# A change to a kernel

A Trainium2 kernel in Tile for eight cores. Each change is traced through the code before it is run; then its result is given, and at the end why.

## The inputs

From the reference program:

~~~python
D_MODEL = 2048
BATCH = 1
SEQ = 256
DEPTH = 2
GRID_W = 64
CTX_LEN = 256
N_MIXERS = 2
MIXER_MLA = 0
MIXER_FOURIER = 1
N_MLA_LAYERS = (DEPTH + 1) // 2
N_FNO_LAYERS = DEPTH // 2
N_HEADS = 16
Q_LORA = 512
KV_LORA = 512
QK_NOPE = 128
QK_ROPE = 64
V_DIM = 128
ROPE_BASE = 10000.0
Q_BLOCK = 128
SM_SCALE = (QK_NOPE + QK_ROPE) ** -0.5
FNO_GROUPS = 8
FNO_GROUP_DIM = D_MODEL // FNO_GROUPS
D_FF = 5632
CONV_W = 3
NORM_EPS = 1e-6
N_MOD = 6
kernel_name = "hybrid_mla_fnet_convffn_dit"
_drawn_inputs = setup_float32
def setup_float32(seed: int = 0) -> dict:
    key = jax.random.key(0)
    ks = jax.random.split(key, 20)
    nrm = jax.random.normal
    f32 = jnp.float32
    D = D_MODEL
    return {
        "x": nrm(ks[0], (BATCH, SEQ, D), f32),
        "c": nrm(ks[1], (BATCH, D), f32),
        "ctx": nrm(ks[2], (BATCH, CTX_LEN, D), f32),
        "c_ctx": nrm(ks[3], (D,), f32),
        "ada_w": nrm(ks[4], (DEPTH, D, N_MOD * D), f32) * D ** -0.5,
        "ada_b": nrm(ks[5], (DEPTH, N_MOD * D), f32) * 0.02,
        "norm1_g": 1.0 + 0.02 * nrm(ks[6], (DEPTH, D), f32),
        "norm2_g": 1.0 + 0.02 * nrm(ks[7], (DEPTH, D), f32),
        "mla_w_dqkv": nrm(ks[8], (N_MLA_LAYERS, D, Q_LORA + KV_LORA + QK_ROPE), f32) * D ** -0.5,
        "mla_q_norm_g": 1.0 + 0.02 * nrm(ks[9], (N_MLA_LAYERS, Q_LORA), f32),
        "mla_kv_norm_g": 1.0 + 0.02 * nrm(ks[10], (N_MLA_LAYERS, KV_LORA), f32),
        "mla_w_uq": nrm(ks[11], (N_MLA_LAYERS, Q_LORA, N_HEADS * (QK_NOPE + QK_ROPE)), f32) * Q_LORA ** -0.5,
        "mla_w_ukv": nrm(ks[12], (N_MLA_LAYERS, KV_LORA, N_HEADS * (QK_NOPE + V_DIM)), f32) * KV_LORA ** -0.5,
        "mla_w_o": nrm(ks[13], (N_MLA_LAYERS, N_HEADS * V_DIM, D), f32) * (N_HEADS * V_DIM) ** -0.5,
        "fno_w": nrm(ks[14], (N_FNO_LAYERS, D, D), f32) * D ** -0.5,
        "ffn_w_up": nrm(ks[15], (DEPTH, D, 2 * D_FF), f32) * D ** -0.5,
        "ffn_conv_w": nrm(ks[16], (DEPTH, CONV_W, 2 * D_FF), f32) * CONV_W ** -0.5,
        "ffn_conv_b": nrm(ks[17], (DEPTH, 2 * D_FF), f32) * 0.02,
        "ffn_w_down": nrm(ks[18], (DEPTH, D_FF, D), f32) * D_FF ** -0.5,
        "final_norm_g": 1.0 + 0.02 * nrm(ks[19], (D,), f32),
    }
def setup_float32(seed=0):
    import zlib
    import numpy as np
    out = dict(_drawn_inputs(seed))
    spreads = {}
    factors = {'norm1_g': 6.941,
     'norm2_g': 2.841,
     'mla_q_norm_g': 8.0,
     'mla_kv_norm_g': 8.0,
     'ffn_conv_b': 3.589,
     'final_norm_g': 2.922}
    for name, (base, spread) in spreads.items():
        noise = np.random.default_rng([zlib.crc32(name.encode()), seed]).standard_normal(out[name].shape)
        drawn = base * np.exp(spread * noise) if base else spread * noise
        out[name] = __import__('jax').numpy.asarray(drawn.astype(out[name].dtype))
    for name, factor in factors.items():
        out[name] = (out[name] * factor).astype(out[name].dtype)
    return out
def setup_inputs():
    return {k: jnp.asarray(v).astype(jnp.bfloat16) for k, v in setup_float32(0).items()}
~~~

## The kernel

This version passes the check below. Parts that the changes do not touch are left out, as marked.

~~~python
import numpy as np
import ml_dtypes
import concourse.bass as bass
import concourse.tile as tile
from concourse import mybir
BF = mybir.dt.bfloat16
F32 = mybir.dt.float32
F16 = mybir.dt.float16
ALU = mybir.AluOpType
ACTF = mybir.ActivationFunctionType
AX = mybir.AxisListType
DEP = mybir.DependencyInfo(mybir.DependencyClass.Sync, mybir.DependencyReason.DATA)
G8 = [list(range(8))]
A8 = ("core_a", "core_b", "hbm")
D = 2048
EPS = 1e-6
DFF = 5632
FF = DFF // 8
# ... lines 19 to 34 left out
def _tables():
    n = np.arange(256)
    rows, cols = n // 64, n % 64
# ... lines 38 to 45 left out
    for base in (0, 32, 64, 96):
# ... lines 47 to 49 left out
    rotT = rot.T
    ident = np.eye(128)
    early = np.concatenate([ident, rotT], 1)
    trig = np.concatenate([cos, sin], 1)
    th = 2 * np.pi * ((n[:, None] * n[None, :]) % 256) / 256.0
    C, S = np.cos(th) / 16.0, np.sin(th) / 16.0
    cs_d = np.concatenate([C, S], 1).reshape(2, 128, 512).transpose(1, 0, 2).reshape(128, 1024)
    cs_n = np.concatenate([C, -S], 1).reshape(2, 128, 512).transpose(1, 0, 2).reshape(128, 1024)
    late = np.concatenate([cs_d, cs_n], 1)
    bf = ml_dtypes.bfloat16
    return early.astype(np.float32).astype(bf), trig.astype(np.float16), late.astype(np.float32).astype(bf)
class _K:
    def __init__(self, tc, ins, outs):
        self.tc, self.nc, self.ins, self.outs = tc, tc.nc, ins, outs
        self.loads = []
        self.ncoll = 0
    def load(self, out, in_):
# ... lines 67 to 71 left out
        for prev, m in reversed(self.loads):
            tot += m
            if tot > CAP:
                self.tc.add_manual_dep(i.ins, prev.ins.name, DEP, reason="window")
# ... lines 76 to 78 left out
    def coll(self, outs, sems):
        self.ncoll += 1
        return self.tc.collective(replica_groups=G8, shared_outs=outs, sems=sems)
    def run(self):
        tc, nc, ins = self.tc, self.nc, self.ins
        early_np, trig_np, late_np = _tables()
        early_d = nc.inline_tensor(early_np, name="early_tab")
        trig_d = nc.inline_tensor(trig_np, name="trig_tab")
        late_d = nc.inline_tensor(late_np, name="late_tab")
        import contextlib
        with contextlib.ExitStack() as st:
            P = lambda name, bufs=1: st.enter_context(tc.sbuf_pool(name=name, bufs=bufs))
            self.cp = P("const")
            self.wp = P("weights")
# ... lines 93 to 99 stand in the diff
        return self.psm.tile(list(shape), dt, name="smt", tag="smt", bufs=2)
    def rsq(self, out, in_, eps, lnk, name, shape):
        t = self.cp.tile(shape, F32, name=name)
        self.nc.scalar.activation(t[:], in_, ACTF.Ln, bias=eps)
        self.nc.scalar.activation(out[:], t[:], ACTF.Exp, scale=-0.5, bias=lnk)
    def body(self, early_d, trig_d, late_d):
        tc, nc, ins = self.tc, self.nc, self.ins
        cp, wp, tp = self.cp, self.wp, self.tp
# ... lines 108 to 138 stand in the diff
            src = ins["ada_w"][l, :, m * 2048 : (m + 1) * 2048][:, bass.ds(pid * 256, 256)]
            src = src.rearrange("(k p) n -> p k n", p=128)
            for q in range(4):
                self.load(w[:, q * 4 : q * 4 + 4, :], src[:, q * 4 : q * 4 + 4, :])
            ada[l, m] = w
        load_ada(0, 1)
        load_ada(0, 0)
        wdq = wp.tile([128, 2, 1152], BF, name="wdq")
# ... lines 147 to 150 left out
        wuq = wp.tile([128, 4, 384], BF, name="wuq")
# ... lines 152 to 155 left out
        wukv = wp.tile([128, 4, 512], BF, name="wukv")
        ksrc = ins["mla_w_ukv"].rearrange("o (t p) n -> p (o t) n", p=128)
        for q in range(2):
            self.load(wukv[:, q * 2 : q * 2 + 2, :], ksrc[:, q * 2 : q * 2 + 2, :])
        trig_o = T_([128, 2, 32], F16, "trig_o")
# ... lines 161 to 181 stand in the diff
        def load_upA(l):
            src = ins["ffn_w_up"][l]
            w = wp.tile([128, 16, 768], BF, name="upA", tag="upA", bufs=1)
            for q in range(8):
                for h in range(2):
                    s = src[q * 256 : (q + 1) * 256, h * DFF : (h + 1) * DFF][:, bass.ds(pid * FF, 384)]
                    self.load(w[:, q * 2 : q * 2 + 2, h * 384 : (h + 1) * 384], s.rearrange("(t p) n -> p t n", p=128))
            up[l, 0] = w
        def load_upB(l):
            src = ins["ffn_w_up"][l]
            w = wp.tile([128, 16, 640], BF, name="upB", tag="upB", bufs=1)
            for q in range(8):
                s = src[q * 256 : (q + 1) * 256, 0:DFF][:, bass.ds(pid * FF + 384, 320)]
                self.load(w[:, q * 2 : q * 2 + 2, 0:320], s.rearrange("(t p) n -> p t n", p=128))
                if q % 2:
                    sq = src[(q - 1) * 256 : (q + 1) * 256, DFF : 2 * DFF]
                    s = sq[:, bass.ds(pid * FF + 384, 256)]
                    self.load(w[:, q * 2 - 2 : q * 2 + 2, 384:640], s.rearrange("(t p) n -> p t n", p=128))
                    s = sq[:, bass.ds(pid * FF + 640, 64)]
                    self.load(w[:, q * 2 - 2 : q * 2 + 2, 320:384], s.rearrange("(t p) n -> p t n", p=128))
            up[l, 1] = w
        def load_dn(l):
            src = ins["ffn_w_down"][l]
            ws = []
            for jj in range(3):
                w = wp.tile([128, 2, 2048], BF, name="dnw", tag=f"dnw{jj}", bufs=1)
# ... lines 208 to 215 left out
        ones = T_([128, 128], BF, "ones")
        V.memset(ones[:], 1.0)
        epsD = T_([128, 4], F32, "epsD")
        V.memset(epsD[:, 3:4], float(np.log(512 ** 0.5)))
        V.memset(epsD[:, 1:2], 512 * EPS)
        mhalf = T_([128, 4], F32, "mhalf")
# ... lines 222 to 277 stand in the diff
        def gemv(l, m, both=False, out=None):
            w = ada[l, m]
            n = 2 if both else 1
            ps = self.sm([128, 2, 2])
# ... lines 282 to 293 left out
        def gvec(l, m, g, name, both=False, k=float(D) ** 0.5):
            o = mods[l, m]
            r = T_([128, 2, 2], F32, name)
            gs = T_([128, 2], F32, name + "s")
            V.tensor_scalar(gs[:], g, k, None, ALU.mult)
            for t in range(2):
# ... lines 300 to 419 stand in the diff
        t2 = tp.tile([128, 256], F32, name="t2", bufs=1)
        V.tensor_tensor(t1[:], qr[:], cosT, ALU.mult)
        V.tensor_tensor(t2[:], rot_ps[:], sinT, ALU.mult)
# ... lines 423 to 432 stand in the diff
        blocks = [(h, qt) for h in range(2) for qt in range(2)]
        pTs = [T_([128, 4, 256], BF, f"pTt{h}", f"pT{h}") for h in range(2)]
        pss, nms, ps_, dgs = {}, {}, {}, {}
        def scores(b):
            h, qt = b
# ... lines 438 to 442 left out
        def soft1(b):
            mx = tp.tile([128, 1], F32, name="mx", bufs=4)
            V.tensor_reduce(mx[:], pss[b][:], AX.X, ALU.max)
            nm = tp.tile([128, 1], F32, name="nm", bufs=4)
            V.tensor_scalar(nm[:], mx[:], -SM, None, ALU.mult)
            p = tp.tile([128, 512], BF, name="p", bufs=4)
            su = tp.tile([128, 1], F32, name="su", bufs=4)
            A.activation(p[:], pss[b][:], ACTF.Exp, bias=nm[:], scale=SM, accum_out=su[:])
            ps_[b], nms[b] = p, su
        def soft2(b):
            ri = tp.tile([128, 1], F32, name="ri", bufs=4)
            V.reciprocal(ri[:], nms[b][:])
            dg = tp.tile([128, 128], BF, name="dg", bufs=4)
            V.tensor_scalar(dg[:], ident, ri[:], None, ALU.mult)
            dgs[b] = dg
        def soft3(b):
            h, qt = b
            pt = self.mm([128, 4, 128])
            for kt in range(4):
                T.matmul(pt[:, kt, :], ps_[b][:, kt * 128 : (kt + 1) * 128], dgs[b][:], start=True, stop=True)
# ... lines 463 to 468 stand in the diff
                kt = kp * 2 + k2
# ... lines 470 to 491 stand in the diff
                A.copy(om[h][:], ops[:])
                inc = cc.remote_dma_broadcast_einops(oall[h][:], om[h][:], remote_sem=cc.sems[h],
                                                     repeat="R p f -> S p R f")
# ... lines 495 to 535 stand in the diff
                             start=t == 0, stop=t == 1)
            return ps
        def rstd_tok(view, name):
            tot = T_([128, 2], F32, name + "t")
            V.tensor_reduce(tot[:], view.rearrange("p r s -> p s r"), AX.X, ALU.add)
            r = T_([128, 2], F32, name)
            tote = T_([128, 2], F32, name + "e")
# ... lines 543 to 571 stand in the diff
                if t == 0:
                    ups[ct] = self.mm([128, 257])
                g, o = (0, (ct % 2) * 384 + (ct // 2) * 128) if ct < 6 else (1, (0, 384, 128, 512, 256)[ct - 6])
                for r in range(8):
                    T.matmul(ups[ct][:], up[l, g][:, 2 * r + t, o : o + 128], rcv[t][:, r, 0:257],
# ... lines 577 to 589 stand in the diff
                bb = tp.tile([128, 1], F32, name="bb", bufs=3)
                V.scalar_tensor_tensor(bb[:], ps[:, 256:257], csum[l][:, ct : ct + 1], cb_(l, ct), ALU.mult, ALU.add)
                a0 = tp.tile([128, 256], F32, name="a0", bufs=2)
                A.activation(a0[:], vt_[:, 1:257], ACTF.Identity, scale=cw_(l, 1, ct), bias=bb[:])
                a1 = tp.tile([128, 256], F32, name="a1", bufs=2)
# ... lines 595 to 609 left out
            with self.coll([y[:] for y in yr], 2) as cc:
                for t in range(2):
                    for s2 in range(4):
                        ps = self.mm([128, 2, 256])
                        for q in range(2):
                            s = s2 * 2 + q
                            f0 = s * 256 + t * 128
                            for j in range(6):
                                n = 128 if j < 5 else 64
                                T.matmul(ps[:, q, :], Wd[j // 2][0:n, j % 2, f0 : f0 + 128], act[0:n, j, :],
                                         start=j == 0, stop=j == 5)
# ... lines 621 to 628 stand in the diff
                ps = self.mm([128, 256])
                for r in range(8):
# ... lines 631 to 674 stand in the diff
            for t in range(2):
                ps = self.mm([128, 256])
                for s in range(2):
                    T.matmul(ps[:], ab[:, s, t * 128 : (t + 1) * 128], csn[:, s, 0:256], start=s == 0, stop=False)
                    T.matmul(ps[:], ab[:, s, 256 + t * 128 : 256 + (t + 1) * 128], csn[:, s, 256:512],
                             start=False, stop=False)
                for k in range(2):
                    T.matmul(ps[:, 0:1], csd[:, k, t * 128 : (t + 1) * 128], shf[:, k : k + 1],
                             start=False, stop=k == 1)
                A.copy(fm[t][:], ps[:])
                inc = cc.remote_dma_broadcast_einops(fall[t][:], fm[t][:], remote_sem=cc.sems[t],
# ... lines 686 to 707 stand in the diff
                tps = self.mm([128, 256], BF)
                for t in range(2):
                    T.transpose(tps[:, t * 128 : (t + 1) * 128], xg[:, t, s * 128 : (s + 1) * 128], ident)
                (A.copy if s else V.tensor_copy)(fp[s][:], tps[:])
                inc = cc.remote_dma_broadcast_einops(fr[s][:], fp[s][:], remote_sem=cc.sems[s], repeat="R p f -> S p R f")
            cc.wait_inc(cc.sems[2], i0, acquire=[fsr[:]])
            for s in range(2):
                cc.wait_inc(cc.sems[s], inc, acquire=[fr[s][:]])
# ... lines 716 to 728 left out
~~~

## The check

Each version is built for the chip and then run in the instruction-level simulator with its race detector on. The run must end, and the outputs must be finite and agree with the reference within bounds. A version can fail by a data race, a semaphore race, a deadlock, NaN or inf, wrong values, a read of memory that it has not written, or a refusal by the build. The simulator fills memory that was never written with NaN and refuses most reads of bytes that still belong to an earlier tile. Tile gives a tile its slot at its first write; tiles of one tag take their slots in the order in which the code first writes them, while other ready work may be reordered; a deadlock over slots is found when the kernel is built.

## Change 1, to the kernel above

~~~diff
--- before.py
+++ after.py
@@ -93,7 +93,9 @@
             self.tp = P("work", 2)
             self.psp = st.enter_context(tc.psum_pool(name="ps", bufs=6))
             self.psm = st.enter_context(tc.psum_pool(name="psm", bufs=1))
-            self.body(early_d, trig_d, late_d)
+            ET = mybir.EngineType
+            with tc.manual_schedule(engines={ET.PE, ET.Activation, ET.DVE, ET.Pool, ET.SP}):
+                self.body(early_d, trig_d, late_d)
     def mm(self, shape=(128, 512), dt=F32):
         return self.psp.tile(list(shape), dt, name="mm", tag="mm")
     def sm(self, shape, dt=F32):
@@ -108,31 +110,31 @@
         V, A, T, PL = nc.vector, nc.scalar, nc.tensor, nc.gpsimd
         T_ = lambda shape, dt, name, tag=None: cp.tile(list(shape), dt, name=name, tag=tag or name)
         pid = nc.sync.partition_id()
-        gpid = PL.partition_id()
+        xtok = T_([128, 2, 2, 256], BF, "xtok")
+        for g, nm in ((1, "x"), (0, "ctx")):
+            A.dma_start(out=xtok[:, g, :, :], in_=ins[nm].rearrange("o (s p) f -> p (o s) f", p=128))
         early = T_([128, 256], BF, "early")
         trig = T_([128, 512], F16, "trig")
-        A.dma_start(out=early[:], in_=early_d[:, :])
         ident, rotT = early[:, 0:128], early[:, 128:256]
         cosT, sinT = trig[:, 0:256], trig[:, 256:512]
+        PL.dma_start(out=early[:], in_=early_d[:, :])
         rc_ = T_([32, 128], BF, "rows_c")
         A.dma_start(out=rc_[0:16, :], in_=ins["c"].rearrange("o (k p) -> (o k) p", p=128))
         A.dma_start(out=rc_[16:32, :], in_=ins["c_ctx"].rearrange("(k p) -> k p", p=128))
-        xtok = T_([128, 2, 2, 256], BF, "xtok")
-        A.dma_start(out=xtok[:, 1, :, :], in_=ins["x"].rearrange("o (s p) f -> p (o s) f", p=128))
-        A.dma_start(out=xtok[:, 0, :, :], in_=ins["ctx"].rearrange("o (s p) f -> p (o s) f", p=128))
+        gpid = PL.partition_id()
         rows = T_([42, 128], BF, "rows")
+        adab = ins["ada_b"].rearrange("l (m f) -> (l m) f", f=2048)
+        for t in range(2):
+            PL.dma_start(out=rows[18 + 12 * t : 30 + 12 * t, :],
+                         in_=adab[:, t * 128 : t * 128 + 1920][:, bass.ds(gpid * 256, 128)])
         A.dma_start(out=rows[0:4, :], in_=ins["norm1_g"].rearrange("l (t p) -> (l t) p", p=128))
         A.dma_start(out=rows[4:8, :], in_=ins["norm2_g"].rearrange("l (t p) -> (l t) p", p=128))
         A.dma_start(out=rows[8:10, :], in_=ins["final_norm_g"].rearrange("(t p) -> t p", p=128))
         A.dma_start(out=rows[10:14, :], in_=ins["mla_q_norm_g"].rearrange("l (t p) -> (l t) p", p=128))
         A.dma_start(out=rows[14:18, :], in_=ins["mla_kv_norm_g"].rearrange("l (t p) -> (l t) p", p=128))
-        adab = ins["ada_b"].rearrange("l (m f) -> (l m) f", f=2048)
-        for t in range(2):
-            PL.dma_start(out=rows[18 + 12 * t : 30 + 12 * t, :],
-                         in_=adab[:, t * 128 : t * 128 + 1920][:, bass.ds(gpid * 256, 128)])
-        L1 = 448
-        pl = wp.tile([128, 8, L1], F16, name="pl1", tag="dnw0", bufs=1)
-        rc1 = wp.tile([128, 8, L1], F16, name="rc1", tag="dnw1", bufs=1)
+        pls = [wp.tile([128, 8, 192 + 64 * i], F16, name=f"pl{i}", tag=f"dnw{i}", bufs=1) for i in range(2)]
+        rc1 = [wp.tile([128, 8, 192 + 64 * i], F16, name=f"rc1{i}", tag="dnw2" if i else "late", bufs=1) for i in range(2)]
+        G = {}
         ada = {}
         def load_ada(l, m):
             w = wp.tile([128, 16, 256], BF, name="adaw", tag="adaw", bufs=3)
@@ -161,21 +163,11 @@
         nc.sync.dma_start(out=trig[:], in_=trig_d[:, :])
         for i in range(2):
             nc.sync.dma_start(out=trig_o[:, i, :], in_=trig_d[:, i * 256 : (i + 1) * 256][:, bass.ds(pid * 32, 32)])
-        cvr = T_([88, 128], BF, "cvr")
-        cw = ins["ffn_conv_w"].rearrange("l k n -> (l k) n")
-        cb = ins["ffn_conv_b"]
-        for (src, n, base, tb) in ((cw, 6, 0, 60), (cb, 2, 66, 86)):
-            for h in range(2):
-                for a in range(n):
-                    s = src[a : a + 1, h * DFF : (h + 1) * DFF][:, bass.ds(pid * FF, 640)]
-                    r0 = base + (h * n + a) * 5
-                    nc.sync.dma_start(out=cvr[r0 : r0 + 5, :], in_=s.rearrange("o (j p) -> (o j) p", p=128))
-                s = src[:, h * DFF : (h + 1) * DFF][:, bass.ds(pid * FF + 640, 64)]
-                nc.sync.dma_start(out=cvr[tb : tb + n, h * 64 : h * 64 + 64], in_=s)
         def load_col(w, src):
             for q in range(4):
                 self.load(w[:, q * 4 : q * 4 + 4, :], src[:, q * 4 : q * 4 + 4, :])
         load_ada(0, 2)
+        load_ada(0, 4)
         wo = wp.tile([128, 16, 256], BF, name="wo", tag="wo", bufs=1)
         load_col(wo, ins["mla_w_o"].rearrange("o (t p) n -> p (o t) n", p=128))
         up, dn = {}, {}
@@ -222,56 +214,34 @@
         V.memset(mhalf[:], -0.5)
         ones32 = T_([128, 128], F32, "ones32")
         PL.memset(ones32[:], 1.0)
+        qrz = {}
+        for h in range(2):
+            qrz[h] = T_([128, 256], F16, f"qrz{h}")
+            PL.memset(qrz[h][:], 0.0)
+        V.memset(epsD[:, 0:1], EPS)
+        dum = T_([128, 4], F32, "dum")
+        sst = T_([128, 4], F32, "sst")
+        xsq = T_([128, 4, 256], BF, "xsq", "pT0")
+        ssp = T_([128, 8], BF, "ssp")
+        ssx = T_([128, 8, 8], BF, "ssx")
+        for i in (2, 3, 0, 1):
+            A.activation(xsq[:, i, :], xtok[:, i // 2, i % 2, :], ACTF.Square, accum_out=sst[:, i : i + 1])
         cps = self.sm([128, 32], BF)
         T.transpose(cps[:], rc_[:, :], ident[0:32, 0:32])
         cs = T_([128, 16, 2], F16, "cs")
         A.activation(cs[:].rearrange("p k v -> p v k"), cps[:].rearrange("p (v k) -> p v k", v=2), ACTF.Silu)
-        dum = T_([128, 4], F32, "dum")
         A.activation(dum[:, 0:1], epsD[:, 1:2], ACTF.Ln)
         A.activation(dum[:, 1:2], epsD[:, 1:2], ACTF.Exp)
-        xT = T_([128, 2, 512], BF, "xT")
-        xps = self.mm([128, 2, 512], BF)
-        for g in range(2):
-            for s in range(2):
-                for t in range(2):
-                    T.transpose(xps[:, t, g * 256 + s * 128 : g * 256 + (s + 1) * 128],
-                                xtok[:, g, s, t * 128 : (t + 1) * 128], ident)
-        sst = T_([128, 4], F32, "sst")
-        xsq = T_([128, 4, 256], BF, "xsq", "pT0")
-        for i in range(4):
-            A.activation(xsq[:, i, :], xtok[:, i // 2, i % 2, :], ACTF.Square, accum_out=sst[:, i : i + 1])
-        ssp = T_([128, 8], BF, "ssp")
         V.tensor_copy(ssp[:, 0:4], sst[:])
         V.tensor_tensor(ssp[:, 4:8], sst[:], ssp[:, 0:4], ALU.subtract)
-        ssx = T_([128, 8, 8], BF, "ssx")
         with self.coll([ssx[:]], 1) as cc:
             inc = cc.remote_dma_broadcast_einops(ssx[:], ssp[:], remote_sem=cc.sems[0], repeat="R p f -> S p R f")
             cc.wait_inc(cc.sems[0], inc, acquire=[ssx[:]])
-        V.tensor_copy(xT[:], xps[:])
         vec = T_([128, 42], F32, "vec")
-        vps = self.sm([128, 42], BF)
-        T.transpose(vps[:], rows[:, :], ident[0:42, 0:42])
-        V.tensor_copy(vec[:], vps[:])
         n1g = lambda l: vec[:, 2 * l : 2 + 2 * l]
         n2g = lambda l: vec[:, 4 + 2 * l : 6 + 2 * l]
         adabv = vec[:, 18:42].rearrange("p (t l m) -> p l m t", t=2, l=2)
         gg = T_([128, 4, 3], F32, "gg")
-        for g in range(3):
-            base = 10 if g == 0 else 14
-            V.tensor_copy(gg[:, :, g], vec[:, base : base + 4])
-        sstot = T_([128, 4], F32, "sstot")
-        V.tensor_reduce(sstot[:], ssx[:].rearrange("p r (v s) -> p s r v", v=2), AX.XY, ALU.add)
-        V.tensor_scalar(sstot[:], sstot[:], 1.0 / D, EPS, ALU.mult, ALU.add)
-        r1t = T_([128, 4], F32, "r1t")
-        PL.tensor_tensor(r1t[:], sstot[:], mhalf[:], ALU.pow)
-        dg1 = T_([128, 4, 128], F32, "dg1", "x1")
-        for i in range(4):
-            V.tensor_scalar(dg1[:, i, :], ident, r1t[:, i : i + 1], None, ALU.mult)
-        r1p = self.mm()
-        T.matmul(r1p[:], ones32[:], dg1[:].rearrange("p s f -> p (s f)"), start=True, stop=True)
-        xr = T_([128, 2, 512], F16, "xr", "pT1")
-        for t in range(2):
-            V.tensor_tensor(xr[:, t, :], xT[:, t, :], r1p[:], ALU.mult)
         v_kv = lambda ap: ap.rearrange("p (g r i) -> p r g i", g=2, r=8)
         v_x = lambda ap: ap.rearrange("p (r i) -> p r i", r=8)
         mods = {}
@@ -300,120 +270,156 @@
                 n = 2 if both else 1
                 V.tensor_scalar(r[:, t, 0:n], o[:, t, 0:n], 1.0, gs[:, t : t + 1], ALU.add, ALU.mult)
             return r
+        vps = self.sm([128, 42], BF)
+        T.transpose(vps[:], rows[:, :], ident[0:42, 0:42])
+        V.tensor_copy(vec[:], vps[:])
+        for g in range(3):
+            base = 10 if g == 0 else 14
+            V.tensor_copy(gg[:, :, g], vec[:, base : base + 4])
         sc1 = gemv(0, 1, both=True)
         G1 = gvec(0, 1, n1g(0), "G1", both=True, k=1.0)
+        xT = T_([128, 2, 256], BF, "xT")
+        xps = self.mm([128, 2, 256], BF)
+        for s in range(2):
+            for t in range(2):
+                T.transpose(xps[:, t, s * 128 : (s + 1) * 128], xtok[:, 1, s, t * 128 : (t + 1) * 128], ident)
+        V.tensor_copy(xT[:], xps[:])
+        sstot = T_([128, 4], F32, "sstot")
+        V.tensor_reduce(sstot[:], ssx[:].rearrange("p r (v s) -> p s r v", v=2), AX.XY, ALU.add)
+        r1l = T_([128, 4], F32, "r1l")
+        r1t = T_([128, 4], F32, "r1t")
+        A.activation(r1l[:], sstot[:], ACTF.Ln, scale=1.0 / D, bias=epsD[:, 0:1])
+        A.activation(r1t[:], r1l[:], ACTF.Exp, scale=-0.5)
+        xn = T_([128, 4, 256], F16, "xn", "pT1")
+        for i in range(4):
+            src = xtok[:, i // 2, i % 2, :]
+            if i % 2:
+                A.activation(xn[:, i, :], src, ACTF.Copy, scale=r1t[:, i : i + 1])
+            else:
+                V.tensor_scalar(xn[:, i, :], src, r1t[:, i : i + 1], None, ALU.mult)
         sh1 = gemv(0, 0, both=True)
         hs = T_([128, 2, 512], F16, "hs")
         for t in range(2):
-            V.tensor_scalar(hs[:, t, 256:512], xr[:, t, 256:512], G1[:, t, 0:1], sh1[:, t, 0:1], ALU.mult, ALU.add)
-            A.activation(hs[:, t, 0:256], xr[:, t, 0:256], ACTF.Identity, scale=G1[:, t, 1:2], bias=sh1[:, t, 1:2])
-        v_main = lambda j: pl[:, :, j * 96 : (j + 1) * 96]
-        for jj in range(2):
-            ps = self.mm([128, 2, 256])
-            for j2 in range(2):
-                j = jj * 2 + j2
-                for t in range(2):
-                    T.matmul(ps[:, j2, :], wdq[:, t, j * 128 : (j + 1) * 128], hs[:, t, 256:512],
-                             start=t == 0, stop=t == 1)
-            for j2 in range(2):
-                j = jj * 2 + j2
-                (V.tensor_copy if j2 else A.copy)(pl[:, :, j * 96 : j * 96 + 32], v_x(ps[:, j2, :]))
-        for j in range(5):
-            ps = self.mm()
-            for t in range(2):
-                if j < 4:
-                    lt = wdq[:, t, 512 + j * 128 : 640 + j * 128]
-                else:
-                    lt = wdq[:, t, 1024:1152]
-                T.matmul(ps[:], lt, hs[:, t, :], start=t == 0, stop=t == 1)
-            if j < 4:
-                dst = pl[:, :, j * 96 + 32 : (j + 1) * 96]
-            else:
-                dst = pl[:, :, 384:448]
-            (V.tensor_copy if j % 2 else A.copy)(dst.rearrange("p r (g i) -> p r g i", g=2), v_kv(ps[:]))
-        with self.coll([rc1[:]], 1) as cc:
-            inc = cc.remote_dma_broadcast_einops(rc1[:], pl[:], remote_sem=cc.sems[0],
-                                                 rearrange="R p S f -> S p R f")
-            cc.wait_inc(cc.sems[0], inc, acquire=[rc1[:]])
-        load_ada(0, 4)
+            xp = self.mm()
+            for i in range(4):
+                T.matmul(xp[:, i * 128 : (i + 1) * 128], xn[:, i, t * 128 : (t + 1) * 128], ident, start=True, stop=True)
+            V.tensor_scalar(hs[:, t, 256:512], xp[:, 256:512], G1[:, t, 0:1], sh1[:, t, 0:1], ALU.mult, ALU.add)
+            A.activation(hs[:, t, 0:256], xp[:, 0:256], ACTF.Identity, scale=G1[:, t, 1:2], bias=sh1[:, t, 1:2])
+        with self.coll([r[:] for r in rc1], 2) as cc:
+            for i in range(2):
+                pl = pls[i]
+                ps = self.mm([128, 2, 256])
+                for j2 in range(2):
+                    j = 2 * i + j2
+                    for t in range(2):
+                        T.matmul(ps[:, j2, :], wdq[:, t, j * 128 : (j + 1) * 128], hs[:, t, 256:512],
+                                 start=t == 0, stop=t == 1)
+                for j2 in range(2):
+                    (V.tensor_copy if j2 else A.copy)(pl[:, :, j2 * 96 : j2 * 96 + 32], v_x(ps[:, j2, :]))
+                for j2 in range(2 + i):
+                    ps = self.mm()
+                    c0 = 512 + (2 * i + j2) * 128
+                    for t in range(2):
+                        T.matmul(ps[:], wdq[:, t, c0 : c0 + 128], hs[:, t, :], start=t == 0, stop=t == 1)
+                    dst = pl[:, :, j2 * 96 + 32 : (j2 + 1) * 96] if j2 < 2 else pl[:, :, 192:256]
+                    dst = dst.rearrange("p r (g i) -> p r g i", g=2)
+                    V.tensor_copy(dst[:, :, 0, :], v_kv(ps[:])[:, :, 0, :])
+                    A.copy(dst[:, :, 1, :], v_kv(ps[:])[:, :, 1, :])
+                inc = cc.remote_dma_broadcast_einops(rc1[i][:], pl[:], remote_sem=cc.sems[i],
+                                                     rearrange="R p S f -> S p R f")
+                if i == 0:
+                    inc0 = inc
+            cc.wait_inc(cc.sems[0], inc0, acquire=[rc1[0][:]])
+            cc.wait_inc(cc.sems[1], inc, acquire=[rc1[1][:]])
         load_ada(0, 3)
         load_upA(0)
+        load_ada(0, 5)
+        load_ada(1, 1)
         load_upB(0)
         load_dn(0)
-        load_ada(0, 5)
-        load_ada(1, 1)
         load_ada(1, 0)
-        late = wp.tile([128, 2048], BF, name="late")
+        late = wp.tile([128, 2048], BF, name="late", tag="late", bufs=1)
         for q in range(2):
             self.load(late[:, q * 1024 : (q + 1) * 1024], late_d[:, q * 1024 : (q + 1) * 1024])
         load_ada(1, 2)
+        load_ada(1, 4)
         fno = wp.tile([128, 16, 256], BF, name="fno", tag="wo", bufs=1)
         load_col(fno, ins["fno_w"].rearrange("o (t p) n -> p (o t) n", p=128))
-        load_ada(1, 4)
+        load_upA(1)
+        load_upB(1)
         load_ada(1, 3)
-        load_upA(1)
         load_ada(1, 5)
-        load_upB(1)
         load_dn(1)
-        psA = self.mm([128, 384])
-        for r in range(8):
-            T.matmul(psA[:], ident, rc1[:, r, 0:384], start=r == 0, stop=r == 7)
-        psB = self.mm([128, 2, 64])
-        for r in range(8):
-            T.matmul(psB[:, 0, :], ident, rc1[:, r, 384:448], start=r == 0, stop=r == 7)
-        csq = T_([128, 384], BF, "csq")
-        A.activation(csq[:], psA[:], ACTF.Square)
-        cg = T_([128, 12, 32], F16, "cg", "x2")
-        V.tensor_tensor(cg[:], psA[:].rearrange("p (a i) -> p a i", i=32),
-                        gg[:].rearrange("p j g -> p (j g)").unsqueeze(2).broadcast_to([128, 12, 32]), ALU.mult)
-        psC = self.mm([128, 96])
-        for j in range(4):
-            T.matmul(psC[:], ones[:], csq[:, j * 96 : (j + 1) * 96], start=j == 0, stop=j == 3)
-        m2 = T_([128, 448], F16, "m2")
-        r2 = T_([128, 96], F32, "r2")
-        self.rsq(r2, psC[:], epsD[:, 1:2], epsD[:, 3:4], "r2a", [128, 96])
-        krx = T_([128, 32], F16, "krx")
-        V.tensor_copy(krx[:], psB[:, 0, 32:64])
-        T.matmul(psB[:, 1, 0:32], rotT, krx[:], start=True, stop=True)
-        V.tensor_copy(m2[:, 384:416], psB[:, 0, 0:32])
-        t3 = T_([128, 2, 32], F32, "t3")
-        V.tensor_tensor(t3[:, 0, :], psB[:, 0, 32:64], trig_o[:, 0, :], ALU.mult)
-        V.tensor_tensor(t3[:, 1, :], psB[:, 1, 0:32], trig_o[:, 1, :], ALU.mult)
-        V.tensor_tensor(m2[:, 416:448], t3[:, 0, :], t3[:, 1, :], ALU.add)
-        V.tensor_tensor(m2[:, 0:384].rearrange("p (j f) -> p j f", j=4),
-                        cg[:].rearrange("p (j g) i -> p j (g i)", g=3),
-                        r2[:].unsqueeze(1).broadcast_to([128, 4, 96]), ALU.mult)
         rc2 = T_([128, 8, 448], F16, "rc2", "B0")
         with self.coll([rc2[:]], 1) as cc:
+            psA = self.mm([128, 384])
+            csq = T_([128, 384], BF, "csq")
+            cg = T_([128, 12, 32], F16, "cg", "x2")
+            psC = self.mm([128, 96])
+            for i in range(2):
+                hc = slice(i * 192, (i + 1) * 192)
+                for r in range(8):
+                    T.matmul(psA[:, hc], ident, rc1[i][:, r, 0:192], start=r == 0, stop=r == 7)
+            psB = self.mm([128, 2, 64])
+            for r in range(8):
+                T.matmul(psB[:, 0, :], ident, rc1[1][:, r, 192:256], start=r == 0, stop=r == 7)
+            for i in range(2):
+                hc = slice(i * 192, (i + 1) * 192)
+                A.activation(csq[:, hc], psA[:, hc], ACTF.Square)
+                V.tensor_tensor(cg[:, i * 6 : i * 6 + 6, :], psA[:, hc].rearrange("p (a i) -> p a i", i=32),
+                                gg[:, i * 2 : i * 2 + 2, :].rearrange("p j g -> p (j g)").unsqueeze(2).broadcast_to([128, 6, 32]),
+                                ALU.mult)
+            krx = T_([128, 32], F16, "krx")
+            V.tensor_copy(krx[:], psB[:, 0, 32:64])
+            for j in range(4):
+                T.matmul(psC[:], ones[:], csq[:, j * 96 : (j + 1) * 96], start=j == 0, stop=j == 3)
+            T.matmul(psB[:, 1, 0:32], rotT, krx[:], start=True, stop=True)
+            m2 = T_([128, 448], F16, "m2")
+            r2 = T_([128, 96], F32, "r2")
+            self.rsq(r2, psC[:], epsD[:, 1:2], epsD[:, 3:4], "r2a", [128, 96])
+            V.tensor_copy(m2[:, 384:416], psB[:, 0, 0:32])
+            t3 = T_([128, 2, 32], F32, "t3")
+            V.tensor_tensor(t3[:, 0, :], psB[:, 0, 32:64], trig_o[:, 0, :], ALU.mult)
+            V.tensor_tensor(t3[:, 1, :], psB[:, 1, 0:32], trig_o[:, 1, :], ALU.mult)
+            V.tensor_tensor(m2[:, 416:448], t3[:, 0, :], t3[:, 1, :], ALU.add)
+            V.tensor_tensor(m2[:, 0:384].rearrange("p (j f) -> p j f", j=4),
+                            cg[:].rearrange("p (j g) i -> p j (g i)", g=3),
+                            r2[:].unsqueeze(1).broadcast_to([128, 4, 96]), ALU.mult)
             inc = cc.remote_dma_broadcast_einops(rc2[:], m2[:], remote_sem=cc.sems[0], repeat="R p f -> S p R f")
             cc.wait_inc(cc.sems[0], inc, acquire=[rc2[:]])
         gemv(0, 2)
         gemv(0, 4)
         G2 = gvec(0, 4, n2g(0), "G2_0")
-        gemv(0, 3)
+        cvr = T_([8, 1408], BF, "cvr")
+        for (nm, r0, n) in (("ffn_conv_w", 0, 6), ("ffn_conv_b", 6, 2)):
+            src = ins[nm]
+            src = src.rearrange("l k (h f) -> (l k) h f", h=2) if n == 6 else src.rearrange("l (h f) -> l h f", h=2)
+            PL.dma_start(out=cvr[r0 : r0 + n, 0:1280].rearrange("a (h f) -> a h f", h=2),
+                         in_=src[:, :, bass.ds(gpid * FF, 640)])
+            PL.dma_start(out=cvr[r0 : r0 + n, 1280:1408].rearrange("a (h f) -> a h f", h=2),
+                         in_=src[:, :, bass.ds(gpid * FF + 640, 64)])
         cq = lambda j: rc2[:, :, j * 96 : j * 96 + 32]
         ckv = lambda j: rc2[:, :, j * 96 + 32 : j * 96 + 96]
-        qn, kn, qrz = {}, {}, {}
+        qn, kn = {}, {}
         qr_ps = self.mm([128, 256])
         for j in range(4):
-            T.matmul(qr_ps[:], wuq[:, j, 256:384], cq(j),
-                     start=j == 0, stop=j == 3)
+            T.matmul(qr_ps[:], wuq[:, j, 256:384], cq(j), start=j == 0, stop=j == 3)
         qr = T_([128, 256], F16, "qr")
         A.copy(qr[:], qr_ps[:])
-        for h in range(2):
-            qrz[h] = T_([128, 256], F16, f"qrz{h}")
-            PL.memset(qrz[h][:], 0.0)
-        for h in range(2):
+        def qproj(h):
             ps = self.mm([128, 256])
             for j in range(4):
                 T.matmul(ps[:], wuq[:, j, h * 128 : (h + 1) * 128], cq(j), start=j == 0, stop=j == 3)
             qn[h] = T_([128, 256], F16, f"qn{h}")
             V.tensor_copy(qn[h][:], ps[:])
+        def kproj(h):
             ps = self.mm()
             for j in range(4):
                 T.matmul(ps[:], wukv[:, j, h * 256 : h * 256 + 128], ckv(j), start=j == 0, stop=j == 3)
             kn[h] = T_([128, 512], F16, f"kn{h}")
             A.copy(kn[h][:], ps[:])
+        qproj(0)
+        kproj(0)
         rot_ps = self.sm([128, 256])
         T.matmul(rot_ps[:], rotT, qr[:], start=True, stop=True)
         t1 = tp.tile([128, 256], F32, name="t1", bufs=1)
@@ -423,10 +429,12 @@
         for h in range(2):
             V.tensor_tensor(qrz[h][h * 64 : h * 64 + 64, :], t1[h * 64 : h * 64 + 64, :],
                             t2[h * 64 : h * 64 + 64, :], ALU.add)
+        qproj(1)
+        kproj(1)
         vt = T_([128, 4, 256], BF, "vt", "xtok")
         ckvc = T_([128, 4, 8, 64], F16, "ckvc", "S1")
         for j in range(4):
-            PL.tensor_copy(ckvc[:, j, :, :], ckv(j))
+            V.tensor_copy(ckvc[:, j, :, :], ckv(j))
         vr = lambda j: wukv[:, j, :].rearrange("p (h f) -> p h f", h=2)[:, :, 128:256]
         oall = [T_([128, 8, 256], BF, f"oall{h}", f"A{h}") for h in range(2)]
         om = [T_([128, 256], BF, f"om{h}") for h in range(2)]
@@ -463,6 +471,7 @@
             qs = slice(qt * 128, (qt + 1) * 128)
             V.tensor_copy(pTs[h][:, 0:2, qs], pt[:, 0:2, :])
             A.copy(pTs[h][:, 2:4, qs], pt[:, 2:4, :])
+        vps_ = {}
         def vproj(kp):
             ps = self.mm([128, 2, 256])
             for k2 in range(2):
@@ -470,22 +479,27 @@
                 for j in range(4):
                     T.matmul(ps[:, k2, :], ckvc[:, j, 2 * kt : 2 * kt + 2, :], vr(j),
                              start=j == 0, stop=j == 3)
-            A.copy(vt[:, kp * 2 : kp * 2 + 2, :], ps[:])
+            vps_[kp] = ps
+        def vcopy(kp):
+            A.copy(vt[:, kp * 2 : kp * 2 + 2, :], vps_[kp][:])
         with self.coll([o[:] for o in oall], 2) as cc:
             for b in blocks:
                 scores(b)
-                if b == (0, 1):
-                    vproj(0)
-                soft1(b)
-                if b == (0, 1):
-                    soft2((0, 0))
+            vproj(0)
+            vproj(1)
+            soft1((0, 0))
+            soft1((0, 1))
+            soft2((0, 0))
+            soft1((1, 0))
             soft2((0, 1))
-            vproj(1)
+            soft1((1, 1))
+            vcopy(0)
+            vcopy(1)
+            soft2((1, 0))
+            soft2((1, 1))
             for h in range(2):
                 for qt in range(2):
                     soft3((h, qt))
-                    if h == 0:
-                        soft2((1, qt))
                 ops = self.mm([128, 256])
                 for kt in range(4):
                     T.matmul(ops[:], vt[:, kt, h * 128 : (h + 1) * 128], pTs[h][:, kt, :], start=kt == 0, stop=kt == 3)
@@ -495,41 +509,29 @@
             for h in range(2):
                 cc.wait_inc(cc.sems[h], inc, acquire=[oall[h][:]])
         A.activation(dum[:, 2:3], epsD[:, 1:2], ACTF.Silu)
-        cvv = T_([128, 88], F32, "cvv")
-        cvp = self.sm([128, 88], BF)
-        T.transpose(cvp[:], cvr[:, :], ident[0:88, 0:88])
+        gemv(0, 3)
+        cvv = T_([128, 11, 8], F32, "cvv")
+        cvp = self.sm([128, 11, 8], BF)
+        for ct in range(11):
+            o = 1280 if ct == 10 else (ct % 2) * 640 + (ct // 2) * 128
+            T.transpose(cvp[:, ct, :], cvr[:, o : o + 128], ident[0:8, 0:8])
         V.tensor_copy(cvv[:], cvp[:])
-        def cw_(l, k, ct):
-            if ct == 10:
-                i = 60 + l * 3 + k
-            else:
-                i = ((ct % 2) * 6 + l * 3 + k) * 5 + ct // 2
-            return cvv[:, i : i + 1]
-        def cb_(l, ct):
-            i = 86 + l if ct == 10 else 66 + ((ct % 2) * 2 + l) * 5 + ct // 2
-            return cvv[:, i : i + 1]
+        cw_ = lambda l, k, ct: cvv[:, ct, l * 3 + k : l * 3 + k + 1]
+        cb_ = lambda l, ct: cvv[:, ct, 6 + l : 7 + l]
         csum = {}
         for l in range(2):
-            s = T_([128, 11], F32, f"csum{l}")
-            for h in range(2):
-                a = cvv[:, (h * 6 + l * 3) * 5 : (h * 6 + l * 3 + 3) * 5].rearrange("p (k j) -> p j k", k=3)
-                V.tensor_reduce(s[:, h:10:2], a, AX.X, ALU.add)
-            V.tensor_reduce(s[:, 10:11], cvv[:, 60 + l * 3 : 63 + l * 3], AX.X, ALU.add)
-            csum[l] = s
-        def colproj(w, src, gate, res, out):
+            csum[l] = T_([128, 11], F32, f"csum{l}")
+            V.tensor_reduce(csum[l][:], cvv[:, :, l * 3 : l * 3 + 3], AX.X, ALU.add)
+        def colproj(w, src):
             pp = [self.mm([128, 256]) for _ in range(2)]
             for h in range(2):
                 for t in range(2):
                     for r in range(8):
                         T.matmul(pp[t][:], w[:, 2 * r + h, t * 128 : (t + 1) * 128], src[h][:, r, :],
                                  start=h == 0 and r == 0, stop=h == 1 and r == 7)
-            for t in range(2):
-                V.scalar_tensor_tensor(out[:, t, :], pp[t][:], gate[:, t, 0:1], res(t), ALU.mult, ALU.add)
-        def ssq_tok(x, name):
-            sq = tp.tile([128, 2, 256], BF, name="sqx", tag="sqx")
+            return pp
+        def ssq_tok(sq):
             ps = self.sm([128, 2])
-            for t in range(2):
-                A.activation(sq[:, t, :], x[:, t, :], ACTF.Square)
             for s in range(2):
                 for t in range(2):
                     T.matmul(ps[:, s : s + 1], sq[:, t, s * 128 : (s + 1) * 128], ones[:, 0:1],
@@ -543,29 +545,37 @@
             V.tensor_scalar(tote[:], tot[:], D * EPS, None, ALU.add)
             PL.tensor_tensor(r[:], tote[:], mhalf[:, 0:2], ALU.pow)
             return r
-        def ffn(l, x, Gm, shm, gate, out, hooks={}):
-            pay = [T_([128, 258 + 2 * t], BF, f"h2p{l}{t}", f"h2p{t}") for t in range(2)]
-            rcv = [T_([128, 8, 258 + 2 * t], BF, f"h2r{l}{t}", f"{'BA'[l]}{t}") for t in range(2)]
-            with self.coll([r[:] for r in rcv], 2) as cc:
+        pays = {}
+        def ffn_prep(l, shm):
+            pays[l] = [T_([128, 258], BF, f"h2p{l}{t}") for t in range(2)]
+            for t in range(2):
+                V.memset(pays[l][t][:, 257:258], 0.0)
+                V.tensor_copy(pays[l][t][:, 256:257], shm[:, t, 0:1])
+        def ffn(l, pp, g1, res, x, Gm, gate, out, gap1, gap2):
+            pay = pays[l]
+            rcv = [T_([128, 8, 258], BF, f"h2r{l}{t}", f"{'BA'[l]}{t}") for t in range(2)]
+            ssr_ = T_([128, 8, 2], BF, f"ssr{l}")
+            ssy = T_([128, 2], BF, f"ssy{l}")
+            sq = tp.tile([128, 2, 256], BF, name="sqx", tag="sqx")
+            with self.coll([r[:] for r in rcv] + [ssr_[:]], 3) as cc:
                 for t in range(2):
-                    PL.memset(pay[t][:, 257 + 2 * t : 258 + 2 * t], 0.0)
-                    V.tensor_copy(pay[t][:, 256:257], shm[:, t, 0:1])
+                    V.scalar_tensor_tensor(x[:, t, :], pp[t][:], g1[:, t, 0:1], res(t), ALU.mult, ALU.add)
                     V.tensor_scalar(pay[t][:, 0:256], x[:, t, :], Gm[:, t, 0:1], None, ALU.mult)
-                    if t == 1:
-                        ps = ssq_tok(x, f"ss{l}")
-                        V.tensor_copy(pay[1][:, 257:259], ps[:])
                     inc = cc.remote_dma_broadcast_einops(rcv[t][:], pay[t][:], remote_sem=cc.sems[t],
                                                          repeat="R p f -> S p R f")
+                    A.activation(sq[:, t, :], x[:, t, :], ACTF.Square)
+                ps = ssq_tok(sq)
+                V.tensor_copy(ssy[:], ps[:])
+                inc2 = cc.remote_dma_broadcast_einops(ssr_[:], ssy[:], remote_sem=cc.sems[2], repeat="R p f -> S p R f")
                 for t in range(2):
                     cc.wait_inc(cc.sems[t], inc, acquire=[rcv[t][:]])
-            rt = rstd_tok(rcv[1][:, :, 257:259], f"rf{l}")
+                cc.wait_inc(cc.sems[2], inc2, acquire=[ssr_[:]])
+            for f in gap1:
+                f()
+            rt = rstd_tok(ssr_[:], f"rf{l}")
             dgf = T_([128, 2, 128], F32, f"dgf{l}", "dgf")
             for s in range(2):
                 V.tensor_scalar(dgf[:, s, :], ident, rt[:, s : s + 1], None, ALU.mult)
-            rps = self.sm([128, 256])
-            T.matmul(rps[:], ones32[:], dgf[:].rearrange("p s f -> p (s f)"), start=True, stop=True)
-            rb = T_([128, 256], F32, f"rb{l}", "rb")
-            A.copy(rb[:], rps[:])
             act = T_([128, 6, 256], BF, f"act{l}", "act")
             sv, ups = {}, {}
             def up_mm(ct, t):
@@ -577,13 +587,17 @@
                              start=t == 0 and r == 0, stop=t == 1 and r == 7)
             for ct in range(4):
                 up_mm(ct, 0)
+            up_mm(0, 1)
+            rps = self.sm([128, 256])
+            T.matmul(rps[:], ones32[:], dgf[:].rearrange("p s f -> p (s f)"), start=True, stop=True)
+            rb = T_([128, 256], F32, f"rb{l}", "rb")
+            A.copy(rb[:], rps[:])
             for ct in range(11):
                 if ct >= 4:
                     up_mm(ct, 0)
-                up_mm(ct, 1)
+                if ct:
+                    up_mm(ct, 1)
                 ps = ups[ct]
-                for f in hooks.get(ct, ()):
-                    f()
                 vt_ = tp.tile([128, 258], F32, name="vt_", bufs=2)
                 V.tensor_tensor(vt_[:, 1:257], ps[:, 0:256], rb[:], ALU.mult)
                 V.tensor_scalar(vt_[:, 0:258:257], ps[:, 256:257].broadcast_to([128, 2]), -1.0, None, ALU.mult)
@@ -621,8 +635,8 @@
                         (V.tensor_copy if s2 % 2 else A.copy)(yp[t][:, s2 * 2 : s2 * 2 + 2, :], ps[:])
                     inc = cc.remote_dma_broadcast_einops(yr[t][:], yp[t][:], remote_sem=cc.sems[t],
                                                          rearrange="R p S f -> S p R f")
-                    for f in hooks.get(20 + t, ()):
-                        f()
+                for f in gap2:
+                    f()
                 for t in range(2):
                     cc.wait_inc(cc.sems[t], inc, acquire=[yr[t][:]])
             for t in range(2):
@@ -631,44 +645,49 @@
                     T.matmul(ps[:], ident, yr[t][:, r, :], start=r == 0, stop=r == 7)
                 V.scalar_tensor_tensor(out[:, t, :], ps[:], gate[:, t, 0:1], x[:, t, :], ALU.mult, ALU.add)
         x1 = T_([128, 2, 256], F32, "x1")
-        colproj(wo, oall, mods[0, 2], lambda t: xT[:, t, 256:512], x1)
         x2 = T_([128, 2, 256], F32, "x2")
-        G = {}
         def mod1(m, g=None):
             def f():
                 gemv(1, m)
                 if g is not None:
                     G[m] = gvec(1, m, g, f"G{m}b")
             return f
+        ffn_prep(0, mods[0, 3])
         gemv5 = T_([128, 2, 2], F32, "mod05")
-        ffn(0, x1, G2, mods[0, 3], gemv5, x2, {
-            6: [lambda: gemv(0, 5, out=gemv5)], 7: [mod1(1, n1g(1))], 9: [mod1(0)], 10: [mod1(2)],
-            20: [mod1(4, n2g(1))], 21: [mod1(3)]})
-        G1b, G2b = G[1], G[4]
+        pp = colproj(wo, oall)
+        ffn(0, pp, mods[0, 2], lambda t: xT[:, t, :], x1, G2, gemv5, x2,
+            [lambda: gemv(0, 5, out=gemv5), mod1(1, n1g(1))], [mod1(0), mod1(2)])
+        G1b = G[1]
         sspay = T_([128, 2], BF, "sspay")
         ssr = T_([128, 8, 2], BF, "ssr")
-        ps = ssq_tok(x2, "ssf")
-        V.tensor_copy(sspay[:], ps[:])
+        hf = T_([128, 2, 256], BF, "hf", "dgf")
+        shf = T_([128, 2], BF, "shf")
+        sqf = tp.tile([128, 2, 256], BF, name="sqx", tag="sqx")
+        V.tensor_scalar(shf[:], mods[1, 0][:, :, 0], 16.0, None, ALU.mult)
         with self.coll([ssr[:]], 1) as cc:
+            for t in range(2):
+                A.activation(sqf[:, t, :], x2[:, t, :], ACTF.Square)
+                V.tensor_scalar(hf[:, t, :], x2[:, t, :], G1b[:, t, 0:1], None, ALU.mult)
+            ps = ssq_tok(sqf)
+            V.tensor_copy(sspay[:], ps[:])
             inc = cc.remote_dma_broadcast_einops(ssr[:], sspay[:], remote_sem=cc.sems[0], repeat="R p f -> S p R f")
             cc.wait_inc(cc.sems[0], inc, acquire=[ssr[:]])
-        hf = T_([128, 2, 256], BF, "hf", "dgf")
-        for t in range(2):
-            V.tensor_scalar(hf[:, t, :], x2[:, t, :], G1b[:, t, 0:1], None, ALU.mult)
-        shf = T_([128, 2], BF, "shf")
-        V.tensor_scalar(shf[:], mods[1, 0][:, :, 0], 16.0, None, ALU.mult)
         csd = late[:, 0:1024].rearrange("p (t n) -> p t n", t=2)
         csn = late[:, 1024:2048].rearrange("p (t n) -> p t n", t=2)
+        dps = []
+        for s in range(2):
+            ps = self.mm()
+            for t in range(2):
+                T.matmul(ps[:], hf[:, t, s * 128 : (s + 1) * 128], csd[:, t, :], start=t == 0, stop=t == 1)
+            dps.append(ps)
+        mod1(4, n2g(1))()
         rtf = rstd_tok(ssr[:], "rtf")
         ab = T_([128, 2, 512], BF, "ab", "hs")
         for s in range(2):
-            ps = self.mm()
-            for t in range(2):
-                T.matmul(ps[:], hf[:, t, s * 128 : (s + 1) * 128], csd[:, t, :], start=t == 0, stop=t == 1)
             if s:
-                V.tensor_scalar(ab[:, s, :], ps[:], rtf[:, s : s + 1], None, ALU.mult)
+                V.tensor_scalar(ab[:, s, :], dps[s][:], rtf[:, s : s + 1], None, ALU.mult)
             else:
-                A.activation(ab[:, s, :], ps[:], ACTF.Copy, scale=rtf[:, s : s + 1])
+                A.activation(ab[:, s, :], dps[s][:], ACTF.Copy, scale=rtf[:, s : s + 1])
         fm = [T_([128, 256], BF, f"fm{t}") for t in range(2)]
         fall = [T_([128, 8, 256], BF, f"fall{t}", f"B{t}") for t in range(2)]
         with self.coll([f[:] for f in fall], 2) as cc:
@@ -686,22 +705,27 @@
                                                      repeat="R p f -> S p R f")
             for t in range(2):
                 cc.wait_inc(cc.sems[t], inc, acquire=[fall[t][:]])
+        mod1(3)()
+        ffn_prep(1, mods[1, 3])
         x3 = T_([128, 2, 256], F32, "x3", "x1")
-        colproj(fno, fall, mods[1, 2], lambda t: x2[:, t, :], x3)
-        gemv(1, 5)
         x4 = T_([128, 2, 256], F32, "x4", "x2")
-        ffn(1, x3, G2b, mods[1, 3], mods[1, 5], x4)
+        pp = colproj(fno, fall)
+        mod15 = T_([128, 2, 2], F32, "mod15")
+        ffn(1, pp, mods[1, 2], lambda t: x2[:, t, :], x3, G[4], mod15, x4,
+            [lambda: gemv(1, 5, out=mod15)], [])
         fg = T_([128, 2], F32, "fg")
         V.tensor_scalar(fg[:], vec[:, 8:10], float(D) ** 0.5, None, ALU.mult)
         xg = T_([128, 2, 256], BF, "xg")
+        sqf = tp.tile([128, 2, 256], BF, name="sqx", tag="sqx")
         for t in range(2):
+            A.activation(sqf[:, t, :], x4[:, t, :], ACTF.Square)
             V.tensor_scalar(xg[:, t, :], x4[:, t, :], fg[:, t : t + 1], None, ALU.mult)
         fsp = T_([128, 2], BF, "fsp")
         fsr = T_([128, 8, 2], BF, "fsr")
         fp = [T_([128, 256], BF, f"fpay{s}") for s in range(2)]
         fr = [wp.tile([128, 8, 256], BF, name=f"frcv{s}", tag=f"dnw{1 + s}", bufs=1) for s in range(2)]
         with self.coll([fsr[:]] + [f[:] for f in fr], 3) as cc:
-            ps = ssq_tok(x4, "sse")
+            ps = ssq_tok(sqf)
             V.tensor_copy(fsp[:], ps[:])
             i0 = cc.remote_dma_broadcast_einops(fsr[:], fsp[:], remote_sem=cc.sems[2], repeat="R p f -> S p R f")
             for s in range(2):
~~~

### Trace

1. The hunks in order.
 - `body` runs under `tc.manual_schedule` on PE, Activation, DVE, Pool, SP.
 - `xtok` loads first; `early` loads from Pool; `gpid` moves; `pls` (tags dnw0, dnw1) and `rc1` (tags late, dnw2) become pairs; `G` is defined early.
 - The old `cvr` loads go; `load_ada(0, 4)` moves up.
 - `qrz`, `sst`, `xsq` move up; the write of `epsD[:, 0:1]` is new; the `dg1`/`xr` norm path goes.
 - `xn` (pT1), `xT` at half size, Ln/Exp for `r1t`, two-part `rc1` exchange, new load order, split `psA` work, rc2 collective opened earlier.
 - `cvr` becomes [8,1408] from Pool; `qproj`, `kproj`; `ckvc` moves to V.
 - Attention order: all scores, both `vproj`, then softmax.
 - `cvv` becomes [128,11,8]; `colproj` and `ssq_tok` are split; `ffn` gets `pays`, `ssr_`, three semaphores and gap lists.
 - The Fourier part computes `dps` before `rtf`; the second ffn and the tail follow suit.

2. Can SP stall for ever in fixed order? Slots of `adaw` number 3. Load order: (0,1), (0,0), (0,2), (0,4), (0,3), (0,5), (1,1), (1,0), (1,2), (1,4), (1,3), (1,5). Load 4 waits on gemv(0,1), load 5 on gemv(0,0), load 6 on gemv(0,2), and so on. PE order of gemv: 01, 00, 02, 04, 03, 05, 11, 10, 12, 14, 13, 15. The orders are identical, so load n+3 waits only for use n.

3. Other SP waits between those. `upB(0)` and `dn(0)` stand after (1,1), which waits on gemv(0,4), before attention. `dn(0)` waits for `pls[0]`, `pls[1]`, `rc1[1]`; `late` waits for `rc1[0]`, read by the `psA` matmuls, which need nothing from those loads. (1,2) waits on gemv(0,5) in gap1, whose own load is earlier. `fno` waits on `colproj(wo, ...)`, before gap1. `upA(1)`, `upB(1)` wait on the first ffn's up matmuls. (1,3) waits on gap2's `mod1(0)`, which uses (1,0). (1,5) waits on `mod1(2)`, which uses (1,2), loaded before `fno`. `dn(1)` waits on the first down matmuls. No edge points forward in a circle through the printed loads.
 One limit: the queue on which the broadcasts are issued is not printed. If it were SP, rc2's broadcast would follow `load_dn(1)`. Nothing in the lines says so; it stays as residual risk.

4. Does fixed order starve PSUM? `mm` has 6 slots. After `kproj(1)`, four scores plus two `vproj` make 6 live tiles. Earlier tiles are released by `V.tensor_copy(qn[h]...)` and `A.copy(kn[h]...)`, which stand earlier on V and A. The seventh, the first `pt` of `soft3`, reuses (0,0)'s bank after `soft1((0, 0))`'s Exp, the first on A. `vproj` needs `ckvc`, copied on V before any `soft1`. Order is consistent.
 In `ffn`: `pp` takes 2, `ups` 4; `pp` is read by `V.scalar_tensor_tensor` before the up loop is reached. ct=4 then takes a freed `pp` slot, ct=10 one freed by ct=4 at the latest. The `sm` tag has 2 slots: `ssq_tok`, gemv, gemv, `rps`, each read on V or A before the next but one.

5. Does PE meet `rps` before its data can exist? It needs `dgf` from V, which needs `rt` from Pool's pow, which needs `ssr_`. That was sent from `ssy`, made from `ssq_tok` matmuls ahead of gap1. V's earlier gap1 work needs only PE work placed earlier. `up_mm(0, 1)` runs before `rps` and the loop skips it for ct 0 by `if ct:`, so ct 0 accumulates t=0 once and t=1 once.

6. New norm path. Is `epsD[:, 0:1]` written? `V.memset(epsD[:, 0:1], EPS)` is above the Ln. Ln(ss/2048 + 1e-6), then Exp with scale -0.5, equals the removed pow. `sst` column i is (g,s) = (i//2, i%2), and `xn[:, i]` uses the same index. `xp[:, i*128...]` gives ctx in 0:256 and x in 256:512, as `hs` expects. Four groups in one bank, each start and stop in one matmul: the Trainium skill states that a first matmul clears bits, not data, over the bank, so finished columns survive. G1 uses k=1.0, correct for a normalised input.

7. Halved exchange. Widths: i=0 is 2×96 = 192, i=1 is 192 + 64 = 256. For i=1, `range(2 + i)` gives j2=2, c0 = 512 + 4·128 = 1024, the rope columns, into 192:256. `psA[:, hc]` places j = 2i, 2i+1 at i·192; `cg` rows i·6..i·6+6 and `gg[:, i*2:i*2+2]` agree. Bytes: `rc1[0]` 8·192·2 = 3072 in late's 4096; `rc1[1]` 4096 in dnw2's 8192. Waits: `sems[0]` with inc0, `sems[1]` with inc, one semaphore each. `psA` groups run one after the other on PE, so the second start comes after the first stop.

8. Convolution vectors. `cvr` rows 0..5 hold l·3+k, rows 6..7 hold l. Every row is written at 0:1280 and 1280:1408, so all 1408 columns are filled. Largest dynamic end: 7·704 + 640 + 64 = 5632 = DFF, in bounds. For ct=3, o = 640 + 128, meaning h=1, j=1; ct=10 takes 1280. `cvp[:, ct, :]` is [128,8] BF from [8,128] BF, with 16-byte even runs, each pair an aligned word, which the Trainium skill gives as landing at its own address. `csum` reduces [128,11,3] to [128,11]; `cw_`, `cb_` index alike.

9. Are payload columns all written? `pays`: 257 by V.memset, 256 by copy of `shm`, 0:256 by `tensor_scalar`. `mods[0, 3]` comes from `gemv(0, 3)`, before `ffn_prep(0, ...)`; `mods[1, 3]` from `mod1(3)()` before `ffn_prep(1, ...)`. The sums moved from columns 257:259 to `ssr_`, whose wait is `cc.sems[2]`. The rhs reads 0:257, inside 258.

10. Tag reuse. B0 goes rc2, h2r0, fall0, then the second ffn's `yr[0]`; rc2's readers, with `scores` last, precede the ffn collective. `xn` on pT1 is read before `pTs`. `vt` on xtok follows the `xn` reads. `hf` on dgf follows `rps`. `x4` on x2 follows `res(t)`. `xT` is read 0:256 in full. `qrz` zeros come from Pool early, then halves from V at partitions 0 and 64, all inputs on the same quadrant.

11. Remaining operands. Pool touches SBUF only: pow, memset, DMA; `ckvc` on V has an SBUF source. V and A both read one bank for `dst[:, :, 0/1, :]` and for `psA`; these are accesses to one tile by two engines, ordered by Tile per bank. `gemv(1, 5, out=mod15)` follows the form used for `gemv5`; its body is left out. `shf` reads `mods[1, 0]`, set in gap2. `G[4]` is set by `mod1(4, n2g(1))()` before the second ffn.
 Space: `cvr` grows by 2560 bytes, payloads by about 1 KiB, `xT` shrinks by 1024; the total cannot be formed.

12. Weighing. No step left a fault standing. The riskiest new access is the fixed SP order against the three `adaw` slots and the shared tags; it is closed by the matching load and gemv orders of step 2 and by `late` waiting only on the `psA` matmuls. The residual risk is a deadlock if an unprinted instruction shares SP. The forecast is a pass.

Verdict before the run: it passes the check (chance of passing: 73 in 100).

### Result

The version passed the check.

## Why change 1 passed

A near version read memory that it had not written, or went out of bounds:

~~~text
concourse.bass_interp.WorkerFailure: Worker process crashed during simulation: 1 (exit code 1), 2 (exit code 1), 4 (exit code 1)
Worker 1 raised ValueError: cvr_651: access pattern [[640, 6], [1, 640]] at element offset 0, with 2-byte elements, spans bytes [0, 1280) of each partition, counted from the tensor's first byte there, but the tensor's bytes there are [0, 256). On trn2 a run past the end does not wrap into the next partition: it lands on whatever is allocated after the tensor in the same one. Keep the access inside the tensor, or allocate one tensor that covers the whole range
(The other workers' errors are in this exception's `raised`, and on stderr.)
~~~

From that version to this one:

~~~diff
--- before.py
+++ after.py
@@ -391,15 +391,12 @@
         gemv(0, 4)
         G2 = gvec(0, 4, n2g(0), "G2_0")
-        cvr = T_([88, 128], BF, "cvr")
-        cw = ins["ffn_conv_w"].rearrange("l k n -> (l k) n")
-        cb = ins["ffn_conv_b"]
-        for (src, n, base, tb) in ((cw, 6, 0, 60), (cb, 2, 66, 86)):
-            for h in range(2):
-                s = src[:, h * DFF : (h + 1) * DFF][:, bass.ds(gpid * FF, 640)]
-                r0 = base + h * n * 5
-                PL.dma_start(out=cvr[r0 : r0 + 5 * n, :].rearrange("(a j) p -> a j p", a=n),
-                             in_=s.rearrange("a (j p) -> a j p", p=128))
-                s = src[:, h * DFF : (h + 1) * DFF][:, bass.ds(gpid * FF + 640, 64)]
-                PL.dma_start(out=cvr[tb : tb + n, h * 64 : h * 64 + 64], in_=s)
+        cvr = T_([8, 1408], BF, "cvr")
+        for (nm, r0, n) in (("ffn_conv_w", 0, 6), ("ffn_conv_b", 6, 2)):
+            src = ins[nm]
+            src = src.rearrange("l k (h f) -> (l k) h f", h=2) if n == 6 else src.rearrange("l (h f) -> l h f", h=2)
+            PL.dma_start(out=cvr[r0 : r0 + n, 0:1280].rearrange("a (h f) -> a h f", h=2),
+                         in_=src[:, :, bass.ds(gpid * FF, 640)])
+            PL.dma_start(out=cvr[r0 : r0 + n, 1280:1408].rearrange("a (h f) -> a h f", h=2),
+                         in_=src[:, :, bass.ds(gpid * FF + 640, 64)])
         cq = lambda j: rc2[:, :, j * 96 : j * 96 + 32]
         ckv = lambda j: rc2[:, :, j * 96 + 32 : j * 96 + 96]
@@ -514,25 +511,16 @@
         A.activation(dum[:, 2:3], epsD[:, 1:2], ACTF.Silu)
         gemv(0, 3)
-        cvv = T_([128, 88], F32, "cvv")
-        cvp = self.sm([128, 88], BF)
-        T.transpose(cvp[:], cvr[:, :], ident[0:88, 0:88])
+        cvv = T_([128, 11, 8], F32, "cvv")
+        cvp = self.sm([128, 11, 8], BF)
+        for ct in range(11):
+            o = 1280 if ct == 10 else (ct % 2) * 640 + (ct // 2) * 128
+            T.transpose(cvp[:, ct, :], cvr[:, o : o + 128], ident[0:8, 0:8])
         V.tensor_copy(cvv[:], cvp[:])
-        def cw_(l, k, ct):
-            if ct == 10:
-                i = 60 + l * 3 + k
-            else:
-                i = ((ct % 2) * 6 + l * 3 + k) * 5 + ct // 2
-            return cvv[:, i : i + 1]
-        def cb_(l, ct):
-            i = 86 + l if ct == 10 else 66 + ((ct % 2) * 2 + l) * 5 + ct // 2
-            return cvv[:, i : i + 1]
+        cw_ = lambda l, k, ct: cvv[:, ct, l * 3 + k : l * 3 + k + 1]
+        cb_ = lambda l, ct: cvv[:, ct, 6 + l : 7 + l]
         csum = {}
         for l in range(2):
-            s = T_([128, 11], F32, f"csum{l}")
-            for h in range(2):
-                a = cvv[:, (h * 6 + l * 3) * 5 : (h * 6 + l * 3 + 3) * 5].rearrange("p (k j) -> p j k", k=3)
-                V.tensor_reduce(s[:, h:10:2], a, AX.X, ALU.add)
-            V.tensor_reduce(s[:, 10:11], cvv[:, 60 + l * 3 : 63 + l * 3], AX.X, ALU.add)
-            csum[l] = s
+            csum[l] = T_([128, 11], F32, f"csum{l}")
+            V.tensor_reduce(csum[l][:], cvv[:, :, l * 3 : l * 3 + 3], AX.X, ALU.add)
         def colproj(w, src):
             pp = [self.mm([128, 256]) for _ in range(2)]
~~~

The place most easily broken is the destination of the `cvr` loads. In the near version, `cvr[r0 : r0 + 5 * n, :].rearrange("(a j) p -> a j p", a=n)` on a [88, 128] tile makes `j` step whole partitions behind the leading `a`. For n = 6 this became the message's `[[640, 6], [1, 640]]` at offset 0: a 640-element run, 1280 bytes, in a row of 128 × 2 = 256 bytes.

The deciding rule is in the message, and the Trainium skill's DMA and SBUF pages agree with it: the partition comes from dim 0 alone, and a later step runs on inside the same partition.

The passing version allocates `cvr = T_([8, 1408], BF, "cvr")` and writes `cvr[r0 : r0 + n, 0:1280].rearrange("a (h f) -> a h f", h=2)`. Here `a` is the partition, and h and f stay inside the row: 2 × 640 = 1280 columns, then 2 × 64 more up to 1408. Rows 0 to 5 and 6 to 7 are all filled. The transposes read `cvr[:, o : o + 128]` at most up to 1280 + 128 = 1408.

The kernel before the change also used [88, 128], but one load per row kept it legal: `out=cvr[r0 : r0 + 5, :]` puts its five pieces on dim 0.

On a chip. No chip run of this version is shown, and a pass in the simulator leaves that open.

The trace in hindsight. Step 8 decided the place the near version broke: it found the row layout, full coverage of 1408 columns and the end 7·704 + 640 + 64 = 5632. It did not ask whether a later dimension of the DMA destination steps partitions, so it stopped short of the rule at stake.

Steps 2 and 3 close the `adaw` order; all twelve loads and uses recount alike. The pass settles step 3's doubt about the broadcasts' queue: no deadlock arises there. Step 4 assumes that `scores` takes `mm` tiles, and step 11 that `gemv` honours `out=`; both rest on left-out lines. The pass shows that the build accepted the space and slots, and that the values agreed.

To carry over. When several small loads into an SBUF tile are merged into one DMA, check that dim 0 alone walks partitions and that every later dimension stays inside the tile's row.
